# A change to a kernel

A Trainium2 kernel in raw Bass. Each change is traced through the code before it is run; then its result is given, and at the end why.

## The inputs

From the reference program:

~~~python
D_MODEL = 1024
BATCH = 1
SEQ = 2048
DEPTH = 1
DEC_BATCH = 8
DEC_SEQ = 4
PAST_LEN = 4096
PAGE_SIZE = 128
HEAD_DIM = 64
D_MIX = D_MODEL
D_CONV = (3 * D_MIX) // 8
N_MEM_HEADS = 4
D_MEMQ = N_MEM_HEADS * HEAD_DIM
D_SWA = D_MIX - D_CONV - D_MEMQ
N_SWA_HEADS = D_SWA // HEAD_DIM
N_SWA_KV = 2
SWA_GROUP = N_SWA_HEADS // N_SWA_KV
D_SWA_KV = N_SWA_KV * HEAD_DIM
N_MEM = 256
CONV_WIDTH = 3
WINDOW = 128
BLOCK = 128
RMS_EPS = 1e-6
NEG_INF = -1e30
SPLIT_SIZES = (D_CONV, D_CONV, D_CONV, D_CONV, D_SWA, D_SWA_KV, D_SWA_KV, D_SWA, D_MEMQ, D_MEMQ)
D_IN = sum(SPLIT_SIZES)
kernel_name = "hymba_conv_swa_sink_alibi_memxattn_step"
_drawn_inputs = setup_inputs
def setup_inputs(seed: int = 0) -> dict:
    key = jax.random.key(seed)
    ks = jax.random.split(key, 20)
    f32 = jnp.float32
    swa_buf = min(WINDOW, PAST_LEN)
    nrm = lambda k, shape, s=1.0: jax.random.normal(k, shape, f32) * s
    return {
        "x_prompt": nrm(ks[0], (BATCH, SEQ, D_MODEL)),
        "x_sample": nrm(ks[1], (DEC_BATCH, DEC_SEQ, D_MODEL)),
        "mem_prompt": nrm(ks[2], (BATCH, N_MEM, D_MODEL)),
        "state_conv": nrm(ks[3], (DEPTH, DEC_BATCH, CONV_WIDTH - 1, D_CONV)),
        "cache_swa_k": nrm(ks[4], (DEPTH, DEC_BATCH, swa_buf, N_SWA_KV, HEAD_DIM)),
        "cache_swa_v": nrm(ks[5], (DEPTH, DEC_BATCH, swa_buf, N_SWA_KV, HEAD_DIM)),
        "cache_mem_k": nrm(ks[6], (DEPTH, DEC_BATCH, N_MEM, N_MEM_HEADS, HEAD_DIM)),
        "cache_mem_v": nrm(ks[7], (DEPTH, DEC_BATCH, N_MEM, N_MEM_HEADS, HEAD_DIM)),
        "pre_norm_g": 1.0 + nrm(ks[8], (DEPTH, D_MODEL), 0.05),
        "post_norm_g": 1.0 + nrm(ks[9], (DEPTH, D_MODEL), 0.05),
        "w_in": nrm(ks[10], (DEPTH, D_MODEL, D_IN), D_MODEL ** -0.5),
        "conv_w": nrm(ks[11], (DEPTH, CONV_WIDTH, D_CONV), CONV_WIDTH ** -0.5),
        "attn_sinks": nrm(ks[12], (DEPTH, N_SWA_HEADS), 0.5),
        "mem_norm_g": 1.0 + nrm(ks[13], (DEPTH, D_MODEL), 0.05),
        "w_mem_k": nrm(ks[14], (DEPTH, D_MODEL, D_MEMQ), D_MODEL ** -0.5),
        "w_mem_v": nrm(ks[15], (DEPTH, D_MODEL, D_MEMQ), D_MODEL ** -0.5),
        "w_out": nrm(ks[16], (DEPTH, D_MIX, D_MODEL), D_MIX ** -0.5),
    }
def setup_inputs(seed=0):
    import zlib
    import numpy as np
    out = dict(_drawn_inputs(seed))
    spreads = {}
    factors = {'attn_sinks': 8.0}
    for name, (base, spread) in spreads.items():
        noise = np.random.default_rng([zlib.crc32(name.encode()), seed]).standard_normal(out[name].shape)
        drawn = base * np.exp(spread * noise) if base else spread * noise
        out[name] = __import__('jax').numpy.asarray(drawn.astype(out[name].dtype))
    for name, factor in factors.items():
        out[name] = (out[name] * factor).astype(out[name].dtype)
    return out
~~~

## The kernel

This version passes the check below. Parts that the changes do not touch are left out, as marked.

~~~python
from contextlib import ExitStack
import concourse.bass as bass
import numpy as np
from concourse import mybir
F32 = mybir.dt.float32
F32R = mybir.dt.float32r
ALU = mybir.AluOpType
ACT = mybir.ActivationFunctionType
AX = mybir.AxisListType
P = 128
D = 1024
KT = D // P
HD = 64
NQ = 4
TP = 512
NBLK = TP // P
NSEQ, ST = 8, 4
NS = NSEQ * ST
GS = 4
TG = GS * ST
NH, NKV, G = 6, 2, 3
MH = 4
NM = 256
W = 128
# ... lines 25 to 27 left out
SCALE = HD ** -0.5
# ... lines 29 to 166 left out
HALF_OF = [slice(0, HD), slice(HD, P)]
LAST_ROWS = [(b, slice(0, D)) for b in range(NBLK - 1)] + [(NBLK - 1, slice(h * FH, (h + 1) * FH)) for h in range(2)]
def layer(nc, x_prompt, x_sample, mem_rows, xt_d, xts_d, mt_d, weights, state_d, kt_d, cache_v, mkt_d, cache_mv, ck_old,
          cv_old, gains, post_g, post_gs, cw_d, sinks, sink_s_d, xs_q, quarters_d, ident_d, bias_d, seen_d, bias_s_d, y_prompt, y_sample, conv_p, k_p,
          v_p, mk_p, mv_p, conv_s, k_old, k_new, v_old, v_new):
    with ExitStack() as ctx:
# ... lines 173 to 186 left out
        y_hi, y_lo = sb("y_hi", [P, KT, TP], F32R), sb("y_lo", [P, KT, TP], F32R)
# ... lines 188 to 206 left out
        q_sb = sb("q_sb", [P, G, TP])
        mq_sb = sb("mq_sb", [P, 2, TP])
        k_sb = sb("k_sb", [P, W + TP])
        v_sb = sb("v_sb", [P, 1 + NBLK, NKV, HD])
# ... lines 211 to 218 left out
        pt = sb("pt", [P, NKV, 2, G, P])
# ... lines 220 to 229 left out
        gate = sb("gate", [P, 5, TP])
# ... lines 231 to 256 left out
        o_sum, mo_sum = sb("o_sum", [P, G, P]), sb("mo_sum", [P, 2 * P])
# ... lines 258 to 266 left out
        osel, mosel = sb("osel", [P, G, TG]), sb("mosel", [P, 2, TG])
        pj = [ctx.enter_context(nc.psum_tensor(f"pj{i}", [P, 512], F32)) for i in range(3)]
        pa = [ctx.enter_context(nc.psum_tensor(f"pa{i}", [P, 512], F32)) for i in range(5)]
# ... lines 270 to 284 left out
        sw_y32, sw_yhi, sw_y = sems("sw_y32 sw_yhi sw_y")
        mm_s, mm_max, mm_exp, mm_p, mm_turned, mm_pt, mm_pv = sems("mm_s mm_max mm_exp mm_p mm_turned mm_pt mm_pv")
        mm_y32, mm_yhi, mm_y = sems("mm_y32 mm_yhi mm_y")
# ... lines 288 to 336 left out
        def load_first(eng, i):
            ks = slice(4 * i * P, 4 * (i + 1) * P)
# ... lines 339 to 341 left out
        def _(sp):
# ... lines 343 to 380 left out
            for q in range(NQ):
                base, n_in = POS[q, "V0"], len(in_tiles(q))
                for t in range(4, n_in + 8 + 4):
# ... lines 384 to 386 left out
                    if t == 4 and q in (1, 2):
                        sp.wait_ge(proj_done, last_unit((q - 1, f"O1{KPS[-1]}")))
                        one = slice((q - 1) * GS, q * GS)
# ... lines 390 to 393 left out
                        for kt in range(2):
                            sp.dma_start(memv_c[:, kt], cache_mv[0, one, kt * P:(kt + 1) * P].rearrange(
# ... lines 396 to 456 left out
        def _(pool):
            step, need = chain(pool, pool_step)
            halves = [slice(a, a + D // 2) for a in range(0, D, D // 2)]
            quarters = [slice(a, a + D // 4) for a in range(0, D, D // 4)]
# ... lines 461 to 504 left out
            for b in range(NBLK):
                pool.wait_ge(o_means, NQ + b)
                one = slice(b, b + 1)
                pool.tensor_tensor(o_rstd[:, one], o_mean[:, one], neg_half[:, one], ALU.pow).then_inc(o_rstds, 1)
        @block.tensor
        def _(pe):
            def mm(out, lhsT, rhs, start, stop):
                return pe.matmul(out, lhsT, rhs, start=start, stop=stop)
            def spread_rstd(bank, a, n, ns, count):
                pe.wait_ge(diags, count)
                last = mm(pa[bank][:, 0:n], ones[:], diag[:, a:a + n], True, True)
                if ns:
                    last = mm(pa[bank][:, n:n + ns], ones[0:NS, :], diag[0:NS, TP:TH], True, True)
                last.then_inc(spread, 1)
            def terms(out, wh, wl, ah, al, first, last):
                mm(out, wh, ah, first, False)
                mm(out, wh, al, False, False)
                return mm(out, wl, ah, False, last)
            def sample_sums():
                pe.wait_ge(o_squares, 2 * NBLK * (SAMPLE_OUT + 1) + 2)
                pe.wait_ge(free_dve, FREE_DVE[SAMPLE_OUT, "O0", 2])
                mm(pa[2][:, 0:2], quarters_of[:], o_parts[:, NBLK, :], True, True).then_inc(s_sums, 1)
# ... lines 527 to 536 left out
            def sample_scores(q):
# ... lines 538 to 542 left out
                for s in range(GS):
                    mm(pa[3][32 * s:32 * s + 32, 0:P + TG], q_bd[:, g * GS + s, :], kt_s[:, s, :], True, True)
                for s in range(GS):
                    for p in range(2):
                        last = mm(pa[4][32 * s:32 * s + 32, 0:NM], mq_bd[:, g * GS + s, p, :], mkt_s[:, s, p, :],
                                  p == 0, p == 1)
                last.then_inc(ss_done, 1)
            def sample_turn(q):
# ... lines 551 to 553 left out
                for kt in range(2):
                    last = pe.transpose(pa[3][:, (2 + kt) * P:(3 + kt) * P], mprob_s[:, kt * P:(kt + 1) * P], ident[:])
                last.then_inc(sp_turned, 1)
            def sample_values(q):
                pe.wait_ge(spt_ready, q)
                for s in range(GS):
                    r = slice(32 * s, 32 * s + 32)
                    mm(pa[4][r, 0:P], pt_s[:, r], v_c[:, s, :], True, False)
                for s in range(GS):
                    r = slice(32 * s, 32 * s + 32)
                    mm(pa[4][r, 0:P], ptn_s[:, r], vn_t[q - 1][:], False, True)
                for kt in range(2):
                    for s in range(GS):
                        r = slice(32 * s, 32 * s + 32)
                        last = mm(pa[4][r, P:3 * P], mpt_s[:, kt, r], memv_c[:, kt, s, :], kt == 0, kt == 1)
# ... lines 569 to 572 left out
                    last = pe.transpose(pa[3][:, n * P:(n + 1) * P], o_s[:, n * P:(n + 1) * P], ident[:])
                last.then_inc(so_turned, 1)
            def swa_scores(q, i):
                if i == 0:
                    wait_used(pe, (q, "Q2", len(chunks(q)) - 1))
                    if q == SAMPLE_OUT + 1:
                        pe.wait_ge(s_mean, 1)
                    if q:
                        pe.wait_ge(free_dve, FREE_DVE[q - 1, "O1", out_blocks(q - 1) - 1])
                else:
                    pe.wait_ge(sw_y32, NBLK * q + i)
                for pair in range(0, NH, 2):
                    for e in range(2):
                        for h in SCORES[pair:pair + 2]:
                            r, place = HALF_OF[h // G], PLACE.index(h)
                            if h == 2 and e == 0:
                                pe.wait_ge(sw_s, NH * (NBLK * q + i) + 1)
                            a, own = (place % 2) * 2 * W + e * HD, i * P + e * HD
                            last = mm(pa[place // 2][HALF_OF[e], a:a + W + HD], q_sb[r, h % G, own:own + HD],
                                      k_sb[r, own:own + W + HD], True, True)
                            if e:
                                last.then_inc(sw_s, 1)
            def swa_turn(q, i):
                for a in range(3):
                    pe.wait_ge(sw_p, 3 * (NBLK * q + i) + a + 1)
                    for e in range(2):
                        last = pe.transpose(pa[a][:, e * P:(e + 1) * P], prob[:, 2 * a + e, 0:P], ident[:])
                    last.then_inc(sw_turned, 1)
            def swa_values(q, i):
# ... lines 602 to 611 stand in the diff
                wait_used(pe, (q, f"M{p}", len(chunks(q)) - 1))
                if i == 0 and q == 0:
                    pe.wait_ge(mv_ready, 2)
                elif i == 0:
                    pe.wait_ge(free_dve, FREE_DVE[q - 1, "O0", out_blocks(q - 1) - 1])
                    pe.wait_ge(h_ready, H_AT[q, 0, KT - 1])
                    pe.wait_ge(so_sel, min(q, 2))
                else:
                    pe.wait_ge(mm_y32, NBLK * q + i)
                for tb in range(2):
                    for e in range(2):
                        for hh in range(2):
                            at_q = gr * 2 * P + tb * P + e * HD
                            last = mm(pa[3 + hh][HALF_OF[e], tb * NM:(tb + 1) * NM], mq_sb[HALF_OF[hh], p, at_q:at_q + HD],
                                      mk_sb[HALF_OF[hh], p, :], True, True)
                last.then_inc(mm_s, 1)
            def mem_turn(q, i):
                for hh in range(2):
                    pe.wait_ge(mm_p, 2 * (NBLK * q + i) + hh + 1)
                    for kt in range(2):
                        for tb in range(2):
                            last = pe.transpose(pa[3 + hh][:, (2 * kt + tb) * P:(2 * kt + tb + 1) * P],
                                                mprob[:, 2 * hh + tb, kt * P:(kt + 1) * P], ident[:])
                    last.then_inc(mm_turned, 1)
            def mem_values(q, i):
                pe.wait_ge(mm_pt, 2 * (NBLK * q + i + 1))
                p = i % 2
                for kt in range(2):
                    for hh in range(2):
                        a = (2 * p + hh) * HD
                        last = mm(pa[3][HALF_OF[hh], 0:2 * P], mv_sb[:, kt, a:a + HD],
                                  mpt[:, hh, kt, :, :].rearrange("p a b -> p (a b)"), kt == 0, kt == 1)
                last.then_inc(mm_pv, 1)
# ... lines 645 to 679 left out
            def warm(n):
                for _ in range(n):
                    mm(pa[2][:, 0:P], ones[:], ones[:], True, True)
            def first_sums():
                pe.wait_ge(x_added, 1)
                for b in range(2):
                    last = mm(pa[4][:, b:b + 1], x_sq[:, 0, b * P:(b + 1) * P], ones[:, 0:1], True, True)
                last.then_inc(x_sums, 1)
            def project_mem(name, part):
# ... lines 689 to 703 left out
                else:
# ... lines 705 to 708 left out
                    rows = slice(b * P, (b + 1) * P)
                    for kk in (2 * (part % 2), 2 * (part % 2) + 1):
                        k = 4 * half + kk
                        out = pa[3 + b][:, 0:NM]
                        mm(out, m_hi[:, k, rows], wh[:, kk, :], k == 0, False)
                        mm(out, m_hi[:, k, rows], wl[:, kk, :], False, False)
                        last = mm(out, m_lo[:, k, rows], wh[:, kk, :], False, k == KT - 1)
# ... lines 716 to 721 left out
            def out_tile(q, half, kp, b):
# ... lines 723 to 737 left out
                if first and half == 0:
                    if b < 3:
                        pe.wait_ge(sw_y32, NBLK * (q + 1))
                    elif b == 3:
                        pe.wait_ge(mm_y32, NBLK * (q + 1))
# ... lines 743 to 750 left out
                for kk in range(2):
                    k = 2 * kp + kk
                    if b == NBLK:
                        raw = w_raw[n % RAW][:].rearrange("p (k f) -> p k f", k=2)
                        for g in range(4):
                            last = mm(out[g * NS:(g + 1) * NS, 0:P], y_s[:, k, :], raw[:, kk, g * P:(g + 1) * P],
                                      first and kk == 0, kp == KPS[-1] and kk == 1)
                        continue
                    yh, yl = y_hi[:, k, b * P:(b + 1) * P], y_lo[:, k, b * P:(b + 1) * P]
                    mm(out[:], yh, wh[:, kk, :], first and kk == 0, False)
                    mm(out[:], yh, wl[:, kk, :], False, False)
                    last = mm(out[:], yl, wh[:, kk, :], False, kp == KPS[-1] and kk == 1)
                last.then_inc(proj_done, 1)
            pe.wait_ge(ones_set, 1)
            for a in range(3):
                for c in range(4):
                    mm(pa[a][:, c * P:(c + 1) * P], ones[:], ones[:], True, True)
            warm(WARM)
            project_first(0)
            first_sums()
            project_first(1)
            spread_rstd(4, 256, 256, NS, 2)
            pe.wait_ge(ident_loaded, 16)
            for q in range(NQ):
                for t, name in enumerate(in_tiles(q)):
                    for part in range(4):
                        s = 4 * t + part
                        if name in MEM_TILES:
                            project_mem(name, part)
                        elif q or name not in FIRST:
                            per = 4 // len(chunks(q))
                            project(q, name, part // per, part % per)
                        if q == 0 and s == M_AT:
                            wait_used(pe, (0, "K0", 1))
                            spread_rstd(1, 0, NM, 0, 3)
                        if s == 0 and q == SAMPLE_OUT + 1:
                            sample_sums()
                        if q in (1, 2):
                            if s == SM_S:
                                sample_scores(q)
                            if s == SM_T:
                                sample_turn(q)
                            if s == SM_V:
                                sample_values(q)
                            if s == SM_O:
# ... lines 796 to 803 stand in the diff
                                if i == 0:
                                    nat_turn(q)
# ... lines 806 to 813 stand in the diff
                            for b in range(NBLK):
                                out_tile(q, half, kp, b)
                        for b in range(NBLK):
                            for kp in KPS[2:]:
                                out_tile(q, half, kp, b)
                        continue
                    for o, kp in enumerate(KPS):
                        for b in range(out_blocks(q)):
                            out_tile(q, half, kp, b)
        @block.scalar
        def _(act):
            def copy(out, in_, scale=1.0):
                return act.activation(out, in_, ACT.Copy, scale=scale)
            def first_square(b, rows=P):
                act.wait_ge(first_loaded[b], 16)
                act.activation(first_rows[0:rows, b, :], first_rows[0:rows, b, :], ACT.Square,
                               accum_out=ssq[0:rows, b:b + 1]).then_inc(squares, 1)
            def row_square(q, b):
                n = STAT[q, b]
                act.wait_ge(row_loaded, (n - 6) * 16)
                act.activation(x_row[:], x_row[:], ACT.Square, accum_out=ssq[:, n:n + 1]).then_inc(squares, 1)
            def h_hi_of(q, c, k):
                if q:
                    act.wait_ge(x_scaled, H_AT[q, c, k] - UNSCALED)
                elif k % 2 == 0:
                    act.wait_ge(xt_loaded[4 * c + k // 2], 16)
                if (q, c, k) == (0, 1, 0):
                    act.wait_ge(xts_loaded, 16)
                copy(piece(h_hi, q, c, k), x_piece(q, c, k), gain[:, 0, k:k + 1]).then_inc(h_his, 1)
            def m_hi_of(k):
                act.wait_ge(m_scaled, k + 1)
                copy(m_hi[:, k, :], m_t[:, k, :], gain[:, 1, k:k + 1]).then_inc(m_his, 1)
            def evac(q, name, c):
# ... lines 847 to 858 left out
                if name[:2] == "MK":
                    copy(mk_sb[:, int(name[2]), :], ps[:, 0:NM]).then_inc(free_act, 1)
                elif name == "K0":
                    act.wait_ge(carried, q)
                    copy(k_sb[:, W + a:W + a + n], ps[:, 0:n]).then_inc(free_act, 1)
                elif name[0] in "QM":
                    j = int(name[1])
                    copy((q_sb if name[0] == "Q" else mq_sb)[:, j, a:a + n], ps[:, 0:n], SCALE).then_inc(free_act, 1)
                elif name == "V0":
                    act.wait_ge(nat_turned, q)
                    copy(v_raw[:, a:a + n], ps[:, 0:n]).then_inc(free_act, 1)
# ... lines 870 to 876 left out
                elif name[:2] == "CC":
# ... lines 878 to 882 left out
                    copy(cc_t[:, a:a + n], ps[:, 0:n]).then_inc(free_act, 1)
            def memory_values():
                for kt in range(2):
                    act.wait_ge(proj_done, UNIT[0, "MV1", kt])
                    copy(mv_sb[:, kt, :], pa[3 + kt][:, 0:NM]).then_inc(mv_ready, 1)
            def values(q):
# ... lines 889 to 892 left out
                if q == 0:
                    for g in range(2):
                        copy(vn_t[g][:], pa[2][0:TG, (2 + g) * P:(3 + g) * P])
                for a in range(2):
                    last = copy(v_sb[:, 1 + 2 * a:3 + 2 * a, :, :].rearrange("p b v d -> p (b v d)"), pa[a][:, 2 * P:4 * P])
# ... lines 898 to 900 left out
                act.activation(prob_s[:], prob_s[:], ACT.Exp, bias=snmx[:], accum_out=ssum[:])
                act.activation(ssexp[:], sink_s[:], ACT.Exp, bias=snmx[:])
                act.activation(mprob_s[:], pa[4][:, 0:NM], ACT.Exp, bias=tnmx[:], accum_out=tsum[:]).then_inc(ss_exp, 1)
            def swa_exp(q, i):
                for a in range(3):
                    act.wait_ge(sw_max, 3 * (NBLK * q + i) + a + 1)
                    for h in (2 * a, 2 * a + 1):
                        last = act.activation(prob[:, h, 0:2 * W + 1], s_sb[:, h, 0:2 * W + 1], ACT.Exp,
                                              bias=nmx[:, h:h + 1], scale=-1.0, accum_out=den[:, h:h + 1])
                    last.then_inc(sw_exp, 1)
            def mem_exp(q, i):
                for hh in range(2):
                    act.wait_ge(mm_max, 2 * (NBLK * q + i) + hh + 1)
                    for u in (2 * hh, 2 * hh + 1):
                        last = act.activation(mprob[:, u, :], pa[3 + hh][:, (u % 2) * NM:(u % 2 + 1) * NM], ACT.Exp,
                                              bias=nmmx[:, u:u + 1], accum_out=msums[:, u:u + 1])
                    last.then_inc(mm_exp, 1)
            def mem_pt(q, i):
                for hh in range(2):
                    act.wait_ge(mm_turned, 2 * (NBLK * q + i) + hh + 1)
                    copy(mpt[:, hh, :, :, :].rearrange("p k t b -> p (k t b)"), pa[3 + hh][:]).then_inc(mm_pt, 1)
            def y_memory(q):
                act.wait_ge(nat_turned, q + 1)
                if q == 0:
                    act.wait_ge(mv_ready, 2)
                    act.wait_ge(v_stored, 16)
                if q in (1, 2):
                    act.wait_ge(so_sel, q)
                if q == NQ - 1:
# ... lines 930 to 942 stand in the diff
                a, n, ns = chunks(q)[c]
                act.wait_ge(cv_y32, CONV[q, j, c])
                last = copy(y_hi[:, j, a:a + n], g_t[:, a:a + n])
                if ns:
                    last = copy(y_s[:, j, :], g_t[:, TP:TH])
                last.then_inc(cv_yhi, 1)
            def out_square(q, half, b):
                bank = ((pa[b] if b < NBLK else pj[PJ[q, "O0", b]]) if half == 0 else
                        pj[PJ[q, "O1", b]] if b < 3 else pa[b - 3])
                act.wait_ge(proj_done, UNIT[q, f"O{half}{KPS[-1]}", b])
                n = FH if b < NBLK else P
                cols = slice(half * n, (half + 1) * n)
                junk = o_nat[:, b, cols] if b < NBLK else o_nat_s[:, cols]
                act.activation(junk, bank[:, 0:n], ACT.Square,
                               accum_out=o_parts[:, b, half:half + 1]).then_inc(o_squares, 1)
            def diag_of(group, first, n, sample=False):
                act.wait_ge(rstds, GROUP[group])
                a = SPAN[group][0]
                for b in range(n):
                    last = copy(diag[:, first + b * P:first + (b + 1) * P], ident[:], rstd[:, a + b:a + b + 1])
                if sample:
                    last = copy(diag[0:NS, TP:TH], ident[0:NS, 0:NS], rstd[0:NS, a + n:a + n + 1])
                last.then_inc(diags, 1)
            def keep(c):
                cols = slice(0, 2 * P) if c == 0 else slice(2 * P, TH)
                act.wait_ge(spread, 1 + c)
                copy(sp_r[:, cols], pa[3 + c][:, 0:cols.stop - cols.start])
                act.activation(sp_r2[:, cols], pa[3 + c][:, 0:cols.stop - cols.start], ACT.Square).then_inc(kept, 1)
            act.dma_start(gain[:], gains).then_inc(gain_loaded, 16)
# ... lines 972 to 981 left out
            copy(w_hi[1][:], w_raw[1][:]).then_inc(first_his, 1)
# ... lines 983 to 992 left out
                if b == 2:
                    keep(0)
            diag_of("b", 256, 2, True)
            keep(1)
            first_square(5)
            first_square(6)
            for q in range(NQ):
                for t, name in enumerate(in_tiles(q)):
                    for part in range(4):
                        s = 4 * t + part
                        per = 4 // len(chunks(q)) if name not in MEM_TILES else 4
                        if part % per == per - 1 and (q or name not in FIRST):
                            evac(q, name, part // per)
                            if name[:2] == "CB":
                                conv_hi(q, int(name[2]), part // per)
                        if q == 0 and s == M_AT - 4:
                            act.wait_ge(spread, 2)
                            diag_of("m", 0, 2)
                        if q + 1 < NQ and name == "CB1" and part == 1:
                            act.wait_ge(spread, 3 + q)
                            diag_of(q + 1, 0, NBLK)
                        if q == 0 and M_AT < s <= M_AT + 4:
                            for k in range(2 * (s - M_AT - 1), 2 * (s - M_AT)):
                                m_hi_of(k)
                        if q == 0 and name == "MV1" and part == 3:
                            memory_values()
                        if q in (1, 2) and s == SM_S:
                            sample_exp(q)
                        if q + 1 < NQ and part == 3 and t + 2 in STAT_TILES:
# ... lines 1022 to 1036 stand in the diff
                            for k in range(2 * (4 * half + o - 1), 2 * (4 * half + o)):
                                h_hi_of(q + 1, 0, k)
                    for b in range(out_blocks(q)):
                        out_square(q, half, b)
        @block.vector
        def _(dve):
            step, need = chain(dve, dve_step)
            def sub(out, whole, high):
                return dve.tensor_tensor(out, whole, high.bitcast(F32), ALU.subtract)
            def means_of(group):
                a, b = SPAN[group]
                dve.wait_ge(squares, b - N_FIRST)
                dve.tensor_scalar(mean[:, a:b], ssq[:, a:b], 1.0 / D, EPS, ALU.mult, ALU.add).then_inc(means, 1)
            def scale_x(q, c, k, bank):
                x = piece(x_t, q, c, k)
                if k == 0:
                    dve.wait_ge(spread, GROUP[q])
                if k % 2 == 0:
                    dve.wait_ge(xt_loaded[4 * c + k // 2], 16 * (q + 1))
                dve.tensor_tensor(x, x, pa[bank][:, 0:chunks(q)[c][1] + chunks(q)[c][2]], ALU.mult).then_inc(x_scaled, 1)
            def h_lo_of(q, c, k):
                dve.wait_ge(h_his, H_AT[q, c, k])
                dve.scalar_tensor_tensor(out=piece(h_lo, q, c, k), in0=x_piece(q, c, k), scalar=gain[:, 0, k:k + 1],
                                         in1=piece(h_hi, q, c, k).bitcast(F32), op0=ALU.mult,
                                         op1=ALU.subtract).then_inc(h_ready, 1)
            def first_lo():
                dve.wait_ge(first_his, 1)
                for a in range(0, D, 2 * P):
                    part = slice(a, a + 2 * P)
                    sub(w_lo[1][:, part], w_raw[1][:, part], w_hi[1][:, part]).then_inc(k_split, 1)
            def raw_evac(name, c):
                a, n, ns = chunks(0)[c]
                cols, width = slice(a, a + n + ns), n + ns
# ... lines 1070 to 1079 left out
                elif name[0] in "QM":
                    j = int(name[1])
                    if ns:
                        for e in range(2):
                            h = G * e + j if name[0] == "Q" else 2 * j + e
                            hs = slice(h * ST, (h + 1) * ST)
                            dve.scalar_tensor_tensor(
                                out=q_bd[HALF_OF[e], :, hs] if name[0] == "Q" else mq_bd[HALF_OF[e], :, j, hs],
                                in0=ps[HALF_OF[e], n:width].rearrange("p (s t) -> p s t", s=NSEQ), scalar=SCALE,
                                in1=r[HALF_OF[e], n:width].rearrange("p (s t) -> p s t", s=NSEQ), op0=ALU.mult, op1=ALU.mult)
# ... lines 1090 to 1099 left out
            def raw_gate(name, c):
                a, n, ns = chunks(0)[c]
                cols, width = slice(a, a + n + ns), n + ns
# ... lines 1103 to 1106 left out
                if name[0] == "Z":
                    j = int(name[1])
                    last = dve.scalar_tensor_tensor(out=gate[:, j, a:a + n], in0=tanh_t[:, t, 0:n], scalar=1.0,
# ... lines 1110 to 1128 left out
            def evac(q, name, c):
# ... lines 1130 to 1136 left out
                cols, width = slice(a, a + n + ns), n + ns
# ... lines 1138 to 1141 left out
                if name[0] == "Z" or name[:2] == "CZ":
                    i = HALF[q, name, c]
                    t = sum(HALF[key] < i and (key[1][0] == "Z" or key[1][:2] == "CZ") for key in HALF) % 2
                    if name[0] == "Z":
# ... lines 1146 to 1148 left out
                        last = dve.scalar_tensor_tensor(out=gate[:, j, a:a + n], in0=tanh_t[:, t, 0:n], scalar=1.0,
# ... lines 1150 to 1192 left out
            def conv_y(q, j, c):
                a, n, ns = chunks(q)[c]
                cols = slice(a, a + n + ns)
# ... lines 1196 to 1200 left out
            def conv_lo(q, j, c):
                a, n, ns = chunks(q)[c]
                dve.wait_ge(cv_yhi, CONV[q, j, c])
                sub(y_lo[:, j, a:a + n], g_t[:, a:a + n], y_hi[:, j, a:a + n]).then_inc(cv_y, 1)
# ... lines 1205 to 1232 left out
            def sample_select(q):
                dve.wait_ge(so_turned, q)
                for kv in range(NKV):
                    src = pa[3][HALF_OF[kv], 0:P].rearrange("p (s x) -> p s x", s=GS)[:, :, kv * G * ST:(kv + 1) * G * ST]
                    dve.tensor_copy(osel[HALF_OF[kv], :, :].rearrange("p g (s t) -> p s g t", s=GS),
                                    src.rearrange("p s (g t) -> p s g t", g=G))
                for hh in range(2):
                    for p in range(2):
                        src = pa[3][HALF_OF[hh], P + p * P:P + (p + 1) * P].rearrange("p (s x) -> p s x", s=GS)
                        h = (2 * p + hh) * ST
                        last = dve.tensor_copy(mosel[HALF_OF[hh], p, :].rearrange("p (s t) -> p s t", s=GS),
                                               src[:, :, h:h + ST])
                last.then_inc(so_sel, 1)
            def sample_y(q):
                g = slice((q - 1) * TG, q * TG)
# ... lines 1248 to 1252 left out
            def swa_max(q, i):
# ... lines 1254 to 1259 left out
                keys = slice(W if i == 0 and q == 0 else 0, 2 * W)
# ... lines 1261 to 1269 left out
            def swa_norm(q, i):
                for a in range(3):
                    hs = slice(2 * a, 2 * a + 2)
                    dve.wait_ge(sw_exp, 3 * (NBLK * q + i) + a + 1)
                    step(dve.reciprocal(rden[:, hs], den[:, hs]))
                    need(step(dve.tensor_tensor(prob[:, hs, 0:W], prob[:, hs, 0:W], prob[:, hs, W:2 * W], ALU.add)))
                    dve.tensor_tensor(prob[:, hs, 0:W], prob[:, hs, 0:W],
                                      rden[:, hs].unsqueeze(2).to_broadcast([P, 2, W]), ALU.mult).then_inc(sw_p, 1)
            def swa_pt(q, i):
                for a, out in enumerate((pt[:, 0, :, 0:2, :], pt[:, 1, :, 0:2, :], pt[:, :, :, 2, :])):
                    dve.wait_ge(sw_turned, 3 * (NBLK * q + i) + a + 1)
                    turned = pa[a][:, 0:2 * P].rearrange("p (e t) -> p e t", e=2)
                    dve.tensor_tensor(out if a < 2 else out.rearrange("p e k t -> p k e t"),
                                      turned.unsqueeze(1).to_broadcast([P, 2, 2, P]),
                                      seen[:].unsqueeze(2).to_broadcast([P, 2, 2, P]), ALU.mult).then_inc(sw_pt, 1)
            def mem_max(q, i):
                dve.wait_ge(mm_s, NBLK * q + i + 1)
                if i == 0 and q:
                    dve.wait_ge(y_stored, rows_stored(q - 1))
                for hh in range(2):
                    dve.tensor_reduce(nmmx[:, 2 * hh:2 * hh + 2], pa[3 + hh][:].rearrange("p (t k) -> p t k", t=2),
                                      AX.X, ALU.max, negate=True).then_inc(mm_max, 1)
            def mem_norm(q, i):
                for hh in range(2):
                    us = slice(2 * hh, 2 * hh + 2)
                    dve.wait_ge(mm_exp, 2 * (NBLK * q + i) + hh + 1)
                    need(step(dve.reciprocal(mrden[:, us], msums[:, us])))
                    dve.tensor_tensor(mprob[:, us, :], mprob[:, us, :],
                                      mrden[:, us].unsqueeze(2).to_broadcast([P, 2, NM]), ALU.mult).then_inc(mm_p, 1)
            def swa_y32_of(q, i):
                dve.wait_ge(sw_pv, NBLK * q + i + 1)
                wait_gate(dve, (q, "Z2", len(chunks(q)) - 1))
                dve.scalar_tensor_tensor(out=o_sum[:], in0=pa[1][:, 0:G * P].rearrange("p (g t) -> p g t", g=G),
                                         scalar=0.5, in1=gate[:, 0:3, i * P:(i + 1) * P], op0=ALU.mult,
                                         op1=ALU.mult).then_inc(sw_y32, 1)
            def swa_y_lo(q, i):
                dve.wait_ge(sw_yhi, NBLK * q + i + 1)
                sub(y_lo[:, 3:6, i * P:(i + 1) * P], o_sum[:], y_hi[:, 3:6, i * P:(i + 1) * P]).then_inc(sw_y, 1)
            def mem_y32_of(q, i):
                gr, p = i // 2, i % 2
                dve.wait_ge(mm_pv, NBLK * q + i + 1)
                wait_gate(dve, (q, f"Z{3 + p}", len(chunks(q)) - 1))
                dve.scalar_tensor_tensor(out=mo_sum[:], in0=pa[3][:, 0:2 * P], scalar=0.5,
                                         in1=gate[:, 3 + p, gr * 2 * P:(gr + 1) * 2 * P], op0=ALU.mult,
                                         op1=ALU.mult).then_inc(mm_y32, 1)
            def mem_y_lo(q, i):
                gr, p = i // 2, i % 2
                cols = slice(gr * 2 * P, (gr + 1) * 2 * P)
                dve.wait_ge(mm_yhi, NBLK * q + i + 1)
                sub(y_lo[:, 6 + p, cols], mo_sum[:], y_hi[:, 6 + p, cols]).then_inc(mm_y, 1)
            def carry(q):
                dve.wait_ge(sw_pv, NBLK * (q + 1))
                dve.tensor_copy(k_sb[:, 0:W], k_sb[:, TP:TP + W])
                dve.tensor_copy(v_sb[:, 0, :, :], v_sb[:, NBLK, :, :]).then_inc(carried, 1)
            squares_before = [0]
            def out_rows(q, half, b):
                bank = ((pa[b] if b < NBLK else pj[PJ[q, "O0", b]]) if half == 0 else
                        pj[PJ[q, "O1", b]] if b < 3 else pa[b - 3])
                squares_before[0] += 1
                dve.wait_ge(o_squares, squares_before[0])
                n = FH if b < NBLK else P
                cols = slice(half * n, (half + 1) * n)
                out, g = (o_nat[:, b, cols], g_post[:, cols]) if b < NBLK else (o_nat_s[:, cols], g_post_s[:, cols])
                dve.tensor_tensor(out, bank[:, 0:n], g, ALU.mult).then_inc(free_dve, 1)
            def last_mean(b):
                dve.wait_ge(o_squares, squares_before[0] + 1)
                need(step(dve.tensor_reduce(o_sums[:, b:b + 1], o_parts[:, b, :], AX.X, ALU.add)))
# ... lines 1337 to 1371 left out
            dve.memset(v_sb[:, 0, :, :], 0.0)
# ... lines 1373 to 1395 left out
            for q in range(NQ):
                names = in_tiles(q)
                for t, name in enumerate(names):
                    for part in range(4):
# ... lines 1400 to 1414 left out
                            dve.wait_ge(const_loaded, N_CONST)
                            dve.tensor_copy(u_s[:, :, :, 0:2], st_in[:])
                        if q == 0 and s == M_AT:
                            for k in range(KT):
                                scale_m(k)
                                if k:
                                    m_lo_of(k - 1)
                            m_lo_of(KT - 1)
                        if s == 0 and q == SAMPLE_OUT + 1:
                            sample_mean()
                        if q and s == ROWS_AT:
                            if q == 1:
                                dve.wait_ge(post_loaded, 3 * 16)
                            final_rows(q - 1)
                        if q in (1, 2):
                            if s == SM_S - 1:
                                sample_keys(q)
                            if s == SM_S:
                                sample_max(q)
                            if s == SM_S + 3:
                                sample_norm(q)
                            if s == SM_T:
                                sample_pt(q)
                            if s == SM_V:
                                sample_rows(q)
                            if s == SM_O + 1:
                                sample_select(q)
                                sample_y(q)
                        if q + 1 < NQ and name == "CH1" and part == 3:
# ... lines 1444 to 1459 stand in the diff
                                mem_norm(q, i)
                if q + 1 < NQ:
                    carry(q)
                if q == 0:
                    dve.wait_ge(post_loaded, 3 * 16)
                for half in range(2):
                    for o in range(4):
                        if q + 1 < NQ and (half, o) in ((0, 1), (0, 2), (0, 3), (1, 0)):
                            for k in range(2 * (4 * half + o - 1), 2 * (4 * half + o)):
                                scale_x(q + 1, 0, k, 4)
                                if k:
                                    h_lo_of(q + 1, 0, k - 1)
                            if (half, o) == (1, 0):
                                h_lo_of(q + 1, 0, KT - 1)
                    for b in range(out_blocks(q)):
                        if half and q == NQ - 1:
                            last_mean(b)
                        out_rows(q, half, b)
                        if half and q == NQ - 1:
                            last_rows(b)
                if q + 1 < NQ:
                    out_means(q)
def constants():
    slopes = np.power(np.float32(2.0), -8.0 * np.arange(1, NH + 1, dtype=np.float32) / NH).astype(np.float32)
    def table(dist, valid):
        b = -(slopes[:, None, None] * np.abs(dist).astype(np.float32)[None])
        return np.where(valid[None], b, np.float32(NEG)).astype(np.float32)
    i, c = np.arange(W)[:, None], np.arange(2 * W)[None]
    dist = i + W - c
# ... lines 1489 to 1491 left out
    for s in range(GS):
# ... lines 1493 to 1495 left out
        own = np.concatenate([np.ones((1, W), bool), np.arange(TG)[None] // ST == s], 1)
        bias_s[32 * s:32 * s + NH * ST] = table(d, (d >= 0) & (d < W) & own).reshape(NH * ST, P + TG)
    seen = np.stack([np.tril(np.ones((W, W), np.float32), -1), np.triu(np.ones((W, W), np.float32))], 1)
    return {"quarters": np.tile(np.eye(NS, dtype=np.float32), (4, 4)), "ident": np.eye(P, dtype=np.float32), "bias": np.ascontiguousarray(bias), "seen": seen, "bias_s": bias_s}
def laid_out(a):
    pairs = np.concatenate([np.arange(h * HD, (h + 1) * HD) for g in range(G) for h in (g, G + g)])
# ... lines 1502 to 1506 left out
    tiles = [w_in.reshape(KT, P, 24, P).transpose(2, 1, 0, 3).reshape(24, P, D),
             a["w_mem_k"][0].reshape(KT, P, 2, P).transpose(2, 1, 0, 3).reshape(2, P, D),
             a["w_mem_v"][0].reshape(2, 4, P, NM).transpose(0, 2, 1, 3).reshape(2, P, D),
             w_out.reshape(4, 2, P, 2, FH).transpose(3, 0, 2, 1, 4).reshape(8, P, D)]
# ... lines 1511 to 1514 left out
    return {
# ... lines 1516 to 1524 left out
        "kt": a["cache_swa_k"][0].reshape(NSEQ, W, P).transpose(2, 0, 1),
# ... lines 1526 to 1543 left out
def returned(o):
    def window(kept, new):
        rows = new.T.reshape(NSEQ, ST, P)
        return np.concatenate([kept, rows], 1).reshape(1, NSEQ, W, NKV, HD)
    return (o["y_prompt"], o["y_sample"].reshape(4, NS, 2, P).transpose(1, 2, 0, 3).reshape(NSEQ, ST, D),
            o["conv_p"].transpose(2, 1, 0).reshape(1, 1, 2, DC),
            o["k_p"].T.reshape(1, 1, W, NKV, HD), o["v_p"].T.reshape(1, 1, W, NKV, HD),
            o["mk_p"].transpose(2, 1, 0).reshape(1, 1, NM, MH, HD),
            o["mv_p"].transpose(1, 0, 2).reshape(1, 1, NM, MH, HD),
# ... lines 1553 to 1569 left out
~~~

## The check

Each version is built for the chip and then run in the instruction-level simulator with its race detector on. The run must end, and the outputs must be finite and agree with the reference within bounds. A version can fail by a data race, a semaphore race, a deadlock, NaN or inf, wrong values, a read of memory that it has not written, or a refusal by the build. The simulator fills memory that was never written with NaN and refuses most reads of bytes that still belong to an earlier tile.

## Change 1, to the kernel above

~~~diff
--- before.py
+++ after.py
@@ -602,10 +602,15 @@
                 pe.wait_ge(sw_pt, 3 * (NBLK * q + i + 1))
                 if i == 0:
                     pe.wait_ge(nat_out, q + 1)
-                for kt in range(2):
+                out = pa[1][:, 0:G * P].rearrange("p (g t) -> p g t", g=G)
+                for e in range(2):
                     for kv in range(NKV):
-                        last = mm(pa[1][HALF_OF[kv], 0:G * P], v_sb[:, i + kt, kv, :],
-                                  pt[:, kv, kt, :, :].rearrange("p a b -> p (a b)"), kt == 0, kt == 1)
+                        mm(out[HALF_OF[kv], :, HALF_OF[e]], v_sb[:, i + e, kv, :],
+                           pt[:, kv, e, :, HALF_OF[e]], e == 0, False)
+                for e in range(2):
+                    for kv in range(NKV):
+                        last = mm(out[HALF_OF[kv], :, HALF_OF[e]], v_sb[HALF_OF[e], i + 1 - e, kv, :],
+                                  pt[HALF_OF[e], kv, 1 - e, :, HALF_OF[e]], False, e == 1)
                 last.then_inc(sw_pv, 1)
             def mem_scores(q, i):
                 gr, p = i // 2, i % 2
@@ -796,8 +801,8 @@
                                 sample_rows_turn(q)
                         for i in range(NBLK):
                             if s == ATT_V[q, i]:
+                                mem_values(q, i)
                                 swa_values(q, i)
-                                mem_values(q, i)
                                 if i == NBLK - 1 and q + 1 < NQ:
                                     spread_rstd(4, 0, TP, 0, 3 + q + 1)
                             if s == ATT_T[q, i]:
@@ -806,8 +811,8 @@
                                 swa_turn(q, i)
                                 mem_turn(q, i)
                             if s == ATT_S[q, i]:
+                                mem_scores(q, i)
                                 swa_scores(q, i)
-                                mem_scores(q, i)
                 for half in range(2):
                     if half and q == NQ - 1:
                         for kp in KPS[:2]:
@@ -930,13 +935,13 @@
                     act.wait_ge(v_stored, 32)
             def swa_y_hi(q, i):
                 act.wait_ge(sw_y32, NBLK * q + i + 1)
+                copy(y_hi[:, 3:6, i * P:(i + 1) * P], o_sum[:]).then_inc(sw_yhi, 1)
+            def mem_y_hi(q, i):
+                act.wait_ge(mm_y32, NBLK * q + i + 1)
                 if i == 0:
                     y_memory(q)
                     if q:
                         act.wait_ge(proj_done, last_unit((q - 1, f"O1{KPS[-1]}")))
-                copy(y_hi[:, 3:6, i * P:(i + 1) * P], o_sum[:]).then_inc(sw_yhi, 1)
-            def mem_y_hi(q, i):
-                act.wait_ge(mm_y32, NBLK * q + i + 1)
                 gr, p = i // 2, i % 2
                 copy(y_hi[:, 6 + p, gr * 2 * P:(gr + 1) * 2 * P], mo_sum[:]).then_inc(mm_yhi, 1)
             def conv_hi(q, j, c):
@@ -1022,15 +1027,15 @@
                             row_square(q + 1, STAT_TILES.index(t + 2))
                         for i in range(NBLK):
                             if s == ATT_V[q, i]:
+                                mem_y_hi(q, i)
                                 swa_y_hi(q, i)
-                                mem_y_hi(q, i)
                             if s == ATT_T[q, i]:
                                 mem_pt(q, i)
                                 if i == 0:
                                     values(q)
                             if s == ATT_S[q, i]:
+                                mem_exp(q, i)
                                 swa_exp(q, i)
-                                mem_exp(q, i)
                 for half in range(2):
                     for o in range(4):
                         if q + 1 < NQ and (half, o) in ((0, 1), (0, 2), (0, 3), (1, 0)):
@@ -1444,16 +1449,16 @@
                             means_of(q + 1)
                         for i in range(NBLK):
                             if s == ATT_V[q, i]:
+                                mem_y32_of(q, i)
                                 swa_y32_of(q, i)
-                                mem_y32_of(q, i)
                             if s == ATT_V[q, i] + 1:
+                                mem_y_lo(q, i)
                                 swa_y_lo(q, i)
-                                mem_y_lo(q, i)
                             if s == ATT_T[q, i]:
                                 swa_pt(q, i)
                             if s == ATT_S[q, i]:
+                                mem_max(q, i)
                                 swa_max(q, i)
-                                mem_max(q, i)
                             if s == ATT_S[q, i] + 3:
                                 swa_norm(q, i)
                             if s == ATT_S[q, i] + 4:
~~~

### Trace

1. The diff, in order.
 - `swa_values`: two matmuls per kv into `pa[1]` become eight narrower ones. Four contract 128 keys, then four contract 64 keys from partitions `HALF_OF[e]`. They read `v_sb` and `pt`; `sw_pv` stays on the last.
 - PE loop: `mem_values` goes before `swa_values`, and `mem_scores` before `swa_scores`.
 - ACT: `y_memory(q)` and the `proj_done` wait move from `swa_y_hi` to `mem_y_hi`. The y_hi pair and the exp pair swap.
 - DVE: the y32, y_lo and max pairs swap.

2. Do the eight matmuls cover every unmasked key? `seen` is `np.tril(..., -1)` for kt=0 (key > query) and `np.triu` for kt=1 (key <= query), on axes key, kt, query.
 - Pass one, e=0: queries 0..63 with kt=0 and all 128 keys. e=1: queries 64..127 with kt=1 and all keys.
 - Pass two, e=0: queries 0..63 with `pt[.., 1, ..]`, keys 0..63, `v_sb[0:64, i+1]`. Keys 64..127 are masked there.
 - Pass two, e=1: queries 64..127 with kt=0, keys 64..127, `v_sb[64:128, i]`. Keys 0..63 never exceed those queries.
 The sum is the old one, with zero terms dropped.

3. Do the flags accumulate correctly? Start is True only in pass one with e=0, once for each kv: partitions 0..63, then 64..127. By the Trainium skill's PSUM page each clears the bank's bits on its own two quadrants. With e=1 the bits of columns 64..127 are clear in each of the three groups, so it overwrites. Pass two finds set bits and adds. The stop flag has no hardware effect by that page. The values agree if the writes land one after another.

4. Are the operands legal? `out` is [64, 3, 64] inside 384 fp32 columns, one bank. In pass two `lhsT` is [64, 64] and `rhs` [64, 3, 64], both starting at partition 64e. Shapes agree and start partitions are 0 or 64.

5. Which PE tiles do the pass-two matmuls occupy? Rows come from the operands' start partition, columns from the output's. In issue order: e=0 kv=0 is (0,0); e=0 kv=1 is (0,64); e=1 kv=0 is (64,0); e=1 kv=1 is (64,64). All write `pa[1]`. Tiles (0,0) and (64,0) both write partitions 0..63; (0,64) and (64,64) both write 64..127. Those pairs are different row tiles in the same bank and quadrants.

6. Does anything order them? The loop body is only `last = mm(...)`. The sole increment, `last.then_inc(sw_pv, 1)`, comes after all four. The waits in front (`sw_pt`, `nat_out`) concern earlier work. Is PE queue order enough? The Trainium skill's PSUM page says different row tiles may not access one bank at the same time, that software must synchronise them, and that such writes into one bank × quadrant raise a collision. Its TensorE page has row tiles running concurrently, starts about 4 ns apart. Here each matmul streams 3*64=192 columns, so (64,0) can start while (0,0) still writes. Disjoint columns (0..63 against 64..127 of each group) do not help: the hazard is by bank and quadrant.

7. Does the kept code treat this as a hazard? `mem_scores` gives each row half hh its own bank, `pa[3 + hh]`. In `swa_scores`, the layout in `swa_pt` puts heads 2 and 5 together in `pa[2]`; they use row halves 0 and 1. Before h=2 there is `pe.wait_ge(sw_s, NH * (NBLK * q + i) + 1)`, PE waiting on its own completion. The definition of `SCORES` is left out, but that wait fits a row-tile guard. Pass two has no such wait. The conflict recurs from q=0, i=0 to q=3, i=3.

8. Can the reordering deadlock? At ATT_S, PE, ACT and DVE all go mem then swa. At ATT_V, PE, DVE and ACT also all go mem then swa. `mem_values` uses `pa[3]` and waits for `mm_pt`; it needs nothing from the same slot's `swa_values`. No cycle shows in the printed lines.

9. Is the moved guard still ahead of the y_hi writes? ACT is FIFO and now issues `mem_y_hi` first. At i=0 its `proj_done` wait precedes both y_hi copies. `swa_y_lo` follows `sw_yhi` and `mem_y_lo` follows `mm_yhi`, so both y_lo writes remain behind the guard.

10. Weighing: mask arithmetic, written bits, shapes and reordered waits hold up. What remains is unsynchronised writes of row tiles 0 and 64 into the same quadrants of `pa[1]`, met in the first attention block. The forecast is a race reported as a PSUM bank conflict.

Verdict before the run: it fails with a data race (chance of passing: 10 in 100).

### Result

The version failed with a data race.

~~~text
PsumBankConflict: PSUM bank conflict (core 0): PE WRITE(pa1) and the earlier PE WRITE(pa1) both use PSUM bank 4, partitions 0-31, and nothing orders them: the earlier instruction is PE instruction #701 and engine PE is only synchronized with PE instructions through #620. PSUM collision: two Tensor Engine matmuls from different row tiles (stationary operands at SBUF partitions 0 and 64, tiling mode 64x64) write the same PSUM bank quadrant (partitions 0-63 and 0-63) without ordering. The PE array runs different row tiles of one tiling mode concurrently; on trn2 this is NRT error 1004 (PSUM_COLLISION) at 4 or more fp32 columns per matmul and silently wrong sums at 1-2 columns.
Prior Instruction I-2510 :  PE Matmult out=[dt.float32@pa1_set:[[512, 64], [128, 3], [1, 64]]] in=[dt.float32@pt_set+384:[[1536, 64], [128, 3], [1, 64]], dt.float32@v_sb_set+128:[[640, 64], [1, 64]]] start_tensor_calc=False stop_tensor_calc=False tile_size=(64, 64) tile_position=(0, 0) 
Current Instruction I-2512 :  PE Matmult out=[dt.float32@pa1_set+64:[[512, 64], [128, 3], [1, 64]]] in=[dt.float32@pt_set+98368:[[1536, 64], [128, 3], [1, 64]], dt.float32@v_sb_set+40960:[[640, 64], [1, 64]]] start_tensor_calc=False stop_tensor_calc=True tile_size=(64, 64) tile_position=(64, 0) 
~~~

## Trying a fix

Steps 5 and 6 found it: I-2510, tile (0, 0), and I-2512, tile (64, 0), are pass two's e=0 and e=1 for kv=0, both on `pa1`, partitions 0-63. Repair: PE waits for e=0's completion before e=1, on its own semaphore, leaving `sw_pv` counts alone.

~~~diff
--- before.py
+++ after.py
@@ -283,5 +283,5 @@
         mv_ready, nat_turned, nat_out, carried = sems("mv_ready nat_turned nat_out carried")
         sw_s, sw_max, sw_exp, sw_p, sw_turned, sw_pt, sw_pv = sems("sw_s sw_max sw_exp sw_p sw_turned sw_pt sw_pv")
-        sw_y32, sw_yhi, sw_y = sems("sw_y32 sw_yhi sw_y")
+        sw_y32, sw_yhi, sw_y, pv_low = sems("sw_y32 sw_yhi sw_y pv_low")
         mm_s, mm_max, mm_exp, mm_p, mm_turned, mm_pt, mm_pv = sems("mm_s mm_max mm_exp mm_p mm_turned mm_pt mm_pv")
         mm_y32, mm_yhi, mm_y = sems("mm_y32 mm_yhi mm_y")
@@ -612,4 +612,7 @@
                         last = mm(out[HALF_OF[kv], :, HALF_OF[e]], v_sb[HALF_OF[e], i + 1 - e, kv, :],
                                   pt[HALF_OF[e], kv, 1 - e, :, HALF_OF[e]], False, e == 1)
+                    if e == 0:
+                        last.then_inc(pv_low, 1)
+                        pe.wait_ge(pv_low, NBLK * q + i + 1)
                 last.then_inc(sw_pv, 1)
             def mem_scores(q, i):
~~~

The wait follows both row-tile-0 matmuls, so neither row-tile-64 matmul can overlap them. `pv_low` rises once per block, and `NBLK * q + i + 1` matches that count; PE waits only on work it has already issued, so no deadlock arises. The patch uses one more semaphore, and the total is not printed. The larger risk is a left-out line that relied on the old swa-before-mem order. The kept flags and masks still agree with step 3. Chance of passing: 85 in 100.

The patched version passed the check.

The pass confirms the repair under the simulator, not on a chip. The patch cures the fault: `pe.wait_ge(pv_low, NBLK * q + i + 1)` puts row tile 64's writes after row tile 0's. It gives up the overlap of those two halves of pass two, and keeps the narrower matmuls and the mem-before-swa order. The feared dependence of a left-out line on the old order did not show.

## Why change 1 failed

The rule that decides comes from the message and from the PSUM page that step 6 cites: matmuls of different row tiles of one tiling mode may run together, so software has to keep their writes to one bank and quadrant apart. Disjoint columns do not help. Before change 1 each matmul of `swa_values` contracted all 128 rows, so no row tiles existed there. The fault would matter on a chip: with 192 columns per matmul, the page gives error 1004 at four or more.

The trace in hindsight. Steps 5 and 6 decided the case, and they hold. Step 3 rightly left its conclusion conditional on the writes landing one after another; the added wait supplies that order between the two row tiles. Step 7 rested partly on the left-out `SCORES` and said so; its finding was not needed for the verdict, though the guard it pointed to, PE waiting on its own completion, is the form that the repair took. The second row-tile pair, (0,64) with (64,64), is not in the message; the same wait covers it. The patched version keeps the reordered mem and swa calls and the moved `y_memory` wait, so the conclusions of steps 8 and 9 are borne out, under the simulator only.

When matmuls contract over only part of the 128 partitions, list the row tile of each one (operand start partition) against its output bank and quadrant; two row tiles of one tiling mode that write one bank and quadrant need separate banks, separate quadrants, or a wait or an explicit drain between them, even on disjoint columns.
